# A change to a kernel

A Trainium2 kernel in Tile. Each change is traced through the code before it is run; then its result is given, and at the end why.

## The inputs

From the reference program:

~~~python
D_MODEL = 1024
BATCH = 1
SEQ = 512
DEPTH = 1
CHUNK = 64
N_HEADS = 16
N_KV_HEADS = 4
HEAD_DIM = 64
WINDOW = 128
WINDOW_CHUNKS = WINDOW // CHUNK
N_BUCKETS = 32
MAX_DISTANCE = 128
LRU_WIDTH = D_MODEL
LRU_BLOCKS = 16
LRU_BLOCK = LRU_WIDTH // LRU_BLOCKS
CONV_WIDTH = 4
LRU_C = 8.0
D_FF = 2816
RMS_EPS = 1e-6
Q_W = N_HEADS * HEAD_DIM
KV_W = N_KV_HEADS * HEAD_DIM
IN_W = Q_W + 2 * KV_W + 2 * LRU_WIDTH
N_BRANCHES = 2
NEG_INF = -1e30
kernel_name = "hybrid_rglru_swa_sink_macaron"
_drawn_inputs = setup_inputs
def setup_inputs(seed: int = 0) -> dict:
    key = jax.random.key(seed)
    ks = jax.random.split(key, 32)
    f32 = jnp.float32
    L, D = DEPTH, D_MODEL
    def nrm(k, shape, scale):
        return jax.random.normal(k, shape, f32) * scale
    def gain(k):
        return 1.0 + 0.05 * jax.random.normal(k, (L, D), f32)
    a0 = jax.random.uniform(ks[10], (L, LRU_WIDTH), f32, 0.9, 0.999)
    return {
        "x": jax.random.normal(ks[0], (BATCH, SEQ, D), f32),
        "ffn1_pre_g": gain(ks[1]),
        "ffn1_w1": nrm(ks[2], (L, D, D_FF), D ** -0.5),
        "ffn1_w3": nrm(ks[3], (L, D, D_FF), D ** -0.5),
        "ffn1_w2": nrm(ks[4], (L, D_FF, D), D_FF ** -0.5),
        "ffn1_post_g": gain(ks[5]),
        "mix_pre_g": gain(ks[6]),
        "w_in": nrm(ks[7], (L, D, IN_W), D ** -0.5),
        "conv_w": nrm(ks[8], (L, CONV_WIDTH, LRU_WIDTH), CONV_WIDTH ** -0.5),
        "conv_b": nrm(ks[9], (L, LRU_WIDTH), 0.02),
        "rg_a_w": nrm(ks[11], (L, LRU_BLOCKS, LRU_BLOCK, LRU_BLOCK), LRU_BLOCK ** -0.5),
        "rg_a_b": nrm(ks[12], (L, LRU_WIDTH), 0.1),
        "rg_x_w": nrm(ks[13], (L, LRU_BLOCKS, LRU_BLOCK, LRU_BLOCK), LRU_BLOCK ** -0.5),
        "rg_x_b": nrm(ks[14], (L, LRU_WIDTH), 0.1),
        "lru_lambda": jnp.log(a0) - jnp.log1p(-a0),
        "w_lru_out": nrm(ks[15], (L, LRU_WIDTH, D), LRU_WIDTH ** -0.5),
        "attn_sinks": nrm(ks[16], (L, N_HEADS), 0.5),
        "rel_bias": nrm(ks[17], (N_BUCKETS, N_HEADS), 0.5),
        "w_attn_out": nrm(ks[18], (L, Q_W, D), Q_W ** -0.5),
        "w_gate": nrm(ks[19], (L, D, N_BRANCHES * D), D ** -0.5),
        "b_gate": nrm(ks[20], (L, N_BRANCHES * D), 0.1),
        "w_o": nrm(ks[21], (L, D, D), D ** -0.5),
        "mix_post_g": gain(ks[22]),
        "ffn2_pre_g": gain(ks[23]),
        "ffn2_w1": nrm(ks[24], (L, D, D_FF), D ** -0.5),
        "ffn2_w3": nrm(ks[25], (L, D, D_FF), D ** -0.5),
        "ffn2_w2": nrm(ks[26], (L, D_FF, D), D_FF ** -0.5),
        "ffn2_post_g": gain(ks[27]),
    }
def setup_inputs(seed=0):
    import zlib
    import numpy as np
    out = dict(_drawn_inputs(seed))
    spreads = {}
    factors = {'rg_a_b': 3.773, 'attn_sinks': 8.0, 'ffn2_post_g': 3.935}
    for name, (base, spread) in spreads.items():
        noise = np.random.default_rng([zlib.crc32(name.encode()), seed]).standard_normal(out[name].shape)
        drawn = base * np.exp(spread * noise) if base else spread * noise
        out[name] = __import__('jax').numpy.asarray(drawn.astype(out[name].dtype))
    for name, factor in factors.items():
        out[name] = (out[name] * factor).astype(out[name].dtype)
    return out
~~~

## The kernel

This version passes the check below. Parts that the changes do not touch are left out, as marked.

~~~python
from contextlib import ExitStack
import numpy as np
import concourse.bass as bass
import concourse.tile as tile
from concourse import mybir
from concourse._compat import with_exitstack
from concourse.masks import make_identity
F32 = mybir.dt.float32
F32R = mybir.dt.float32r
AF = mybir.ActivationFunctionType
ALU = mybir.AluOpType
P = 128
# ... lines 13 to 40 left out
def hybrid_layer(ctx: ExitStack, tc: tile.TileContext, a: dict, out: bass.AP):
# ... lines 42 to 45 left out
    sb = ctx.enter_context(tc.tile_pool(name="sb", bufs=NSLOT))
    pp = ctx.enter_context(tc.tile_pool(name="pp", bufs=8, space=bass.MemoryType.PSUM))
    uid = [0]
    def slot(shape, dt=F32, name="s"):
        uid[0] += 1
        return sb.tile(shape, dt, tag="slot", name=f"{name}_{uid[0]}")
    def bank(name="ps"):
# ... lines 53 to 78 left out
    paired = set()
# ... lines 80 to 104 left out
    raws, pairs = {}, {}
    loaded = set()
# ... lines 107 to 116 left out
    def split_dma(r, src, shape=(P, D), hi=None):
        lo = slot(list(shape), F32R, name="wlo")
        if hi is None:
# ... lines 120 to 124 left out
    def split_to(n):
        while st["split"] < min(n, len(order)) and st["split"] not in paired:
# ... lines 127 to 129 left out
            if order[k] in BY_DMA:
                nm, i = order[k]
                pairs[k] = split_dma(r, a[nm][i * P : (i + 1) * P, :])
            else:
# ... lines 134 to 140 left out
                pairs[k] = (hi, lo)
            st["split"] += 1
    def get(nm, i, ahead=2, rawahead=3):
        k = st["get"]
        assert order[k] == (nm, i), (order[k], nm, i)
        dma_to(k + 1 + ahead)
        split_to(k + 1 + ahead)
        dma_to(st["split"] + rawahead)
        st["get"] += 1
        return pairs.pop(k)
# ... lines 151 to 155 left out
    def point(flush=False):
        now[0] += 1
        while True:
            first = min((d[0] for d in due), default=None)
            if first is None or (first > now[0] and not flush):
# ... lines 161 to 167 left out
    def mm_feat(ps, w, c0=0, c1=SEQ, xh=None, xl=None, ks=range(KT)):
        wh, wl = w
        for k in ks:
            s = slice(k * P, (k + 1) * P)
            h_ = uT[:, 0, k, c0:c1] if xh is None else xh[k][:, c0:c1]
            l_ = uT[:, 1, k, c0:c1] if xl is None else xl[k][:, c0:c1]
# ... lines 174 to 178 left out
    def unit(nm, i, **kw):
        w = get(nm, i)
        ps = bank("f")
# ... lines 182 to 217 left out
    def post_norm(acc, t, gpost, scale, dst, after=None, last=False, eps=D * EPS, mid=None, part=None, ns=(0, 1)):
# ... lines 219 to 223 left out
        for j, n in enumerate(ns):
            c, x, o = cs[n], acc[n], part and part[n]
            if o is not None:
# ... lines 227 to 243 left out
    def norms(acc, t, gpost, scale, gpre, spill, eps, mid=None, part=None):
# ... lines 245 to 248 left out
        def half(n, c):
# ... lines 250 to 253 left out
        post_norm(acc, t, gpost, scale * NEWT, h[t], half, eps=eps, mid=mid, part=part)
# ... lines 255 to 262 left out
    def transpose_mm(hg):
        banks = []
        for half in range(2):
            ps = bank("tr")
            for k in range(4):
                kk = half * 4 + k
# ... lines 269 to 271 left out
    def transpose_out(banks, t, xf=None, parts=(0, 1)):
        c = slice(t * P, (t + 1) * P)
        for half, ps in enumerate(banks):
            ks = slice(half * 4, half * 4 + 4)
# ... lines 276 to 282 left out
    def transpose_xf(banks, t, xf, halves=(0, 1)):
        for half in halves:
            ps = banks[half]
            v = ps.rearrange("p (k c) -> p k c", k=4)
            act.activation(xf[half, t // 2][:, :, (t % 2) * P : (t % 2 + 1) * P], v, AF.Copy)
    def tok_gemm(nm, xs, n, R, gpost_name, scale, gpre_name, first, x_to=None, xf=None, spill=False, then=None, eps=None, pre=None):
        F = n - R
        acc = {}
        w = {}
        def accs(t):
            if t not in acc:
                acc[t] = [bank("acc"), bank("acc")]
            return acc[t]
        x_to = x_to or (lambda k: None)
        if pre:
            pre.run()
            acc.update(pre.accs)
        else:
            both = min(2, F)
            for k in range(both):
                x_to(k + 1)
                w[k] = get(nm, k, ahead=both - k + 1)
            for tt in ((0, 1), (2, 3)):
                for k in range(both):
                    for t in tt:
                        mm_tok(accs(t), xs[k], t, w[k], k == 0, False)
                        if t % 2:
                            point()
            for k in range(both, F):
                x_to(k + 2)
                w[k] = get(nm, k, ahead=2 + (R - 2) * (k + 1) // F)
                for t in range(NT):
                    mm_tok(accs(t), xs[k], t, w[k], k == 0, False)
# ... lines 316 to 319 left out
        for i, k in enumerate(tail):
            x_to(F + i + 1)
            w[k] = get(nm, k, ahead=max(0, len(tail) - 1 - i), rawahead=2)
# ... lines 323 to 327 left out
        ep = lambda t: D * EPS if eps is None else eps[:, t : t + 1]
        split_to(st["get"] + len(first))
        dma_to(st["split"] + 2)
        for t in range(NT):
            for n_ in range(2):
                for k in tail:
                    new = k == tail[0] and (t > 1 and n_ == 1 if pre else k == 0)
                    mm_tok(accs(t), xs[k], t, w[k], new, k == tail[-1], (n_,), bool(pre))
# ... lines 336 to 344 left out
                trs[t - 1] = transpose_mm(us[t - 1])
            if t == NT - 2:
                transpose_out(trs[t - 1], t - 1)
            us[t] = norms(acc[t], t, gpost, scale, gpre, spill, ep(t), part=pre and pre.part(t))
            if t == 1:
                transpose_out(trs[t - 1], t - 1, xf)
        if not gpre_name:
            return
        t = NT - 1
        ws, bs = [], []
        def start(ks=range(KT)):
            i = len(bs)
            ws.append(get(*first[i], ahead=len(first) - 1 - i, rawahead=2))
            bs.append(bank("f"))
            if i < len(first) - 1:
                mm_feat(bs[i], ws[i], 0, 256, ks=ks)
        def between():
            transpose_out(trs[t - 1], t - 1, parts=(0,))
            transpose_xf(trs[t - 2], t - 2, xf, (0,))
        start(range(3))
        trs[t - 1] = transpose_mm(us[t - 1])
        mm_feat(bs[0], ws[0], 0, 256, ks=range(3, KT))
        us[t] = norms(acc[t], t, gpost, scale, gpre, spill, ep(t), between, pre and pre.part(t))
        transpose_out(trs[t - 1], t - 1, parts=(1,))
        transpose_xf(trs[t - 2], t - 2, xf, (1,))
        start()
        start(range(1))
        trs[t] = transpose_mm(us[t])
        transpose_out(trs[t], t)
        transpose_xf(trs[t - 1], t - 1, xf)
        transpose_xf(trs[t], t, xf)
        if then:
            then()
        k0, k1 = range(KT // 2), range(KT // 2, KT)
        mm_feat(bs[2], ws[2], 0, 256, ks=k0[1:])
        start()
        get_ahead()
        mm_feat(bs[0], ws[0], 256, 512)
        mm_feat(bs[1], ws[1], 256, 512)
        mm_feat(bs[2], ws[2], 256, 512, ks=k0)
        mm_feat(bs[2], ws[2], ks=k1)
        mm_feat(bs[3], ws[3])
        return bs
    def get_ahead():
        split_to(st["get"] + 2)
        dma_to(st["split"] + 3)
    def silu_mul(ps1, ps3, t=None, out=None):
        t = t or slot([P, 2, SEQ], name="sw")
        act.activation(t[:, 0, :], ps1, AF.Silu)
        out = t[:, 1, :] if out is None else out
        dve.tensor_tensor(out=out, in0=ps3, in1=t[:, 0, :], op=ALU.mult)
        return out
    class Hidden:
        def __init__(self, seq):
            self.seq, self.f, self.t, self.done, self.eo = seq, {}, {}, 0, {}
        def place(self, f, own=None):
            if f in self.seq:
                return own
            g = f // 4
            if g not in self.eo:
                self.eo[g] = [slot([P, 2, SEQ], name="hEO") for _ in range(2)]
            return self.eo[g][f % 2][:, f // 2 % 2, :]
        def to(self, n):
            while self.done < min(n, len(self.seq)) and self.seq[self.done] in self.f:
                k = self.seq[self.done]
                hT = slot([P, 2, SEQ], F32R, name="hT")
                split2(hT[:, 0, :], hT[:, 1, :], self.f.pop(k))
                self.t[k] = hT
                self.done += 1
        def __getitem__(self, k):
            return self.t[k]
    class Halves:
        OPERANDS = {"m1": ("b11", 0, 0), "m2": ("b21", 1, 0), "m5": ("b12", 0, 1), "m6": ("b22", 0, 0), "m7": ("b11", 0, 1),
                    "m3": ("b22", 1, 0), "m4": ("b21", 1, 1)}
        BANK = {"m1": "bu", "m6": "bu", "m7": "bu", "m4": "bu", "m5": "bx", "m3": "bx", "m2": "bc"}
        def __init__(self, nm, hid, hooks, gs, names):
            self.nm, self.hid, self.hooks, self.gs, self.names = nm, hid, hooks, gs, names
            self.G = G = len(gs)
            self.loads = [(b, i) for bs in (("b11", "b12"), ("b22", "b21")) for i in range(G) for b in bs]
            if G > 4:
# ... lines 425 to 431 stand in the diff
            return bass.AP(tensor=src.tensor, offset=src.offset + row * D + 512 * (int(b[2]) - 1), ap=[[D, P], [2 * P * D, 2], [1, 512]])
        def load(self, n):
            while self.loaded < min(n, len(self.loads)):
                b, i = self.loads[self.loaded]
                self.raw[b, i] = slot([P, 2, 512], name=f"raw_{self.nm}")
                sp.dma_start(out=self.raw[b, i], in_=self.src(b, i))
                self.loaded += 1
        def x(self, i, odd, half):
            return self.hid.eo[self.gs[i]][odd][:, :, half * 256 : half * 256 + 256]
        def T(self, o, p, q, i):
            dve.tensor_tensor(out=self.raw[o, i], in0=self.raw[p, i], in1=self.raw[q, i], op=ALU.subtract)
        def S(self, o, p, q, i, op=ALU.subtract):
            dve.tensor_tensor(out=self.x(i, *o), in0=self.x(i, *p), in1=self.x(i, *q), op=op)
# ... lines 445 to 454 stand in the diff
                self.S((0, 0), (0, 1), (0, 0), i)
            elif m == "m2":
                if i >= T2_EARLY:
                    self.t2(i)
                self.T("b11", "b22", "b11", i)
                self.S((1, 0), (1, 0), (0, 0), i)
            elif m == "m6":
                self.S((0, 1), (1, 1), (0, 0), i)
                if self.G > 4:
                    self.T("b21", "b21", "b22", i)
                    del self.raw["b22", i]
            elif m == "m7":
                if self.G == 4:
                    self.T("b21", "b21", "b22", i)
                    del self.raw["b22", i]
# ... lines 470 to 482 stand in the diff
                lo = slot([P, 2, 512], F32R, name="wlo")
                if u < U_SLOTS:
                    xs = slot([P, 2, 2, 256], F32R, name="hx")
                else:
                    xs = uT[:, :, (u + 1) % 8, :].rearrange("p e (j c) -> p e j c", j=2)
                if again:
                    split2(hi, lo, self.cast.pop(i))
                elif m == "m3":
                    act.activation(lo, f32(hi), AF.Copy, scale=-1.0)
                    pool.dma_start(out=lo, in_=self.src(b, i), accum_op=ALU.add)
                else:
                    src = self.raw[b, i]
                    act.activation(hi, src, AF.Copy)
# ... lines 496 to 502 stand in the diff
                        dve.tensor_tensor(out=lo, in0=src, in1=f32(hi), op=ALU.subtract)
                split2(xs[:, 0, :, :], xs[:, 1, :, :], self.x(i, odd, half))
                self.ops[u] = hi, lo, xs
                if self.cast_at <= u < self.cast_at + G:
                    n = u - self.cast_at
                    if G > 4:
                        self.cast[n] = slot([P, 2, 512], name=f"raw_{self.nm}")
                        sp.dma_start(out=self.cast[n], in_=self.src("b22", n))
                    else:
                        self.cast[n] = slot([P, 2, 512], F32R, name="whi")
                        pool.dma_start(out=self.cast[n], in_=self.src("b22", n))
                self.sums(m, i)
        def unit(self, u, ts=(0, 1)):
            m, i = self.names[u // self.G], u % self.G
            key = self.BANK[m]
            start = key not in self.bank
            if start:
                self.bank[key] = [bank("hw") for _ in range(2)]
            hi, lo, xs = self.ops[u]
            if ts[-1] == 1:
                del self.ops[u]
            for j in range(2):
                for t in ts:
                    ps, c = self.bank[key][t], slice(t * P, (t + 1) * P)
                    pe.matmul(ps, xs[:, 0, j, c], hi[:, j, :], start=start and j == 0, stop=False, skip_group_check=True)
                    pe.matmul(ps, xs[:, 0, j, c], lo[:, j, :], start=False, stop=False, skip_group_check=True)
                    pe.matmul(ps, xs[:, 1, j, c], hi[:, j, :], start=False, stop=i == self.G - 1, skip_group_check=True)
        def out(self, m):
            k, b = {"m1": ("q1", "bu"), "m5": ("q5", "bx"), "m6": ("u", "bu"), "m7": ("q5", "bu")}[m]
            if m != "m7":
                self.c[k] = slot([P, 2, 512], name="hc")
            for t, ps in enumerate(self.bank[b]):
                o = self.c[k][:, t, :]
                if m == "m7":
                    dve.tensor_tensor(out=o, in0=ps, in1=o, op=ALU.add)
                else:
                    act.activation(o, ps, AF.Copy)
        def part(self, t):
            if t < 2:
                return [self.c["q1"][:, t, :], self.c["u"][:, t, :]]
            return [None, self.c["q5"][:, t - 2, :]]
        def step(self, u, ts=(0, 1)):
            self.prep(u + LEAD)
            for fn in self.hooks.get(u, ()):
                fn()
            self.unit(u, ts)
            m = self.names[u // self.G]
            if u % self.G == self.G - 1 and m in ("m1", "m5", "m6", "m7"):
                later(0, lambda: self.out(m), 0)
            point()
        def run(self):
            for u in range(7 * self.G):
                self.step(u)
            self.hid.eo.clear()
            for t in range(NT):
                n0 = self.bank["bc" if t < 2 else "bu"][t % 2]
                self.accs[t] = [n0, self.bank["bx"][t] if t < 2 else bank("acc")]
            self.bank.clear()
    def blocks(nm, hid, pairs, late, h_src, gs, names, marks):
        hooks = {u: [] for u in range(7 * len(gs))}
        def tail_tile(n):
            hid.to(n + 1)
            split_to(st["get"] + n + 1)
        def h_back(t):
            h[t] = slot([P, D], name="h")
            sp.dma_start(out=h[t], in_=h_src(t))
        for at_, fn in zip(marks, (lambda n: dma_to(st["get"] + n + 1), tail_tile, h_back)):
            for n, u in enumerate(at_):
# ... lines 571 to 579 stand in the diff
        tail, G, w = list(hid.seq), half.G, {}
        gpost = []
        half.hooks[GPOST_AT].append(lambda: gpost.append(bcast(gpost_name)))
        for u in range(5 * G):
            half.step(u)
        for i, k in enumerate(tail):
            w[k] = get(nm, k, ahead=len(tail) - 1 - i, rawahead=0)
        acc = {t: [half.bank["bc"][t], half.bank["bx"][t]] for t in range(2)}
        def classical(t, n, new=False):
            for k in tail:
                mm_tok(acc[t], hid[k], t, w[k], new and k == tail[0], k == tail[-1], (n,), True)
        def norm(t, ns, last=False):
            o = slot([P, D], name="o")
            def store(nn, c):
                sp.dma_start(out=out[t * P : (t + 1) * P, c], in_=o[:, c])
            post_norm(acc[t], t, gpost[0], scale * NEWT, o, store, last, part=half.part(t), ns=ns)
        for t in range(2):
            for n in range(2):
                classical(t, n)
            half.prep(5 * G + LEAD + 1 + t)
            norm(t, (0, 1))
        for u in range(5 * G, 6 * G):
            half.step(u)
        for t in range(2, 4):
            acc[t] = [half.bank["bu"][t - 2], bank("acc")]
            classical(t, 1, True)
        for t in range(2, 4):
            for u in range(6 * G, 7 * G):
                half.step(u, (t - 2,))
            classical(t, 0)
            norm(t, (1, 0), t == 3)
    QH = 4 * P
    def mm_s(wa, x, ps, more=False, mark=True):
        wh, wl = wa
        for k in range(4):
            s = slice(k * P, (k + 1) * P)
            xh, xl = x(0, k), x(1, k)
            first = k == 0 and not more
            pe.matmul(ps, wh[:, s], xh, start=first, stop=False, skip_group_check=True)
            pe.matmul(ps, wl[:, s], xh, start=False, stop=False, skip_group_check=True)
            pe.matmul(ps, wh[:, s], xl, start=False, stop=k == 3, skip_group_check=True)
        if mark:
            point()
    class Pairs:
        def __init__(self, names, f0, f1, X, hid=None, R=None):
            self.R, self.more = R, None
            self.jobs = [(nm, f) for f in range(f0, f1, 2) for nm in names]
            self.na, self.X, self.hid = names[0], X, hid
            self.k0 = order.index((self.na, f0))
            self.w, self.c1, self.ready = {}, {}, set()
        def raws(self, m):
            k, more = self.k0 + 2 * len(self.jobs), max(0, m + 1 - len(self.jobs))
            dma_to(min(self.k0 + 2 * m + 2, k) + (0 if self.more else more))
            if self.more and more:
                self.more(more)
        def prep(self, m, i, eng=None):
            if m >= len(self.jobs) or (m, i) in self.ready:
                return
            self.ready.add((m, i))
            k = self.k0 + 2 * m
            if i == 0:
                if k not in loaded or k + 1 not in loaded:
                    self.raws(m)
                s12, s34 = slot([P, 2 * QH], name="S12"), slot([P, 2 * QH], name="S34")
                self.w[m] = {"r": (raws.pop(k), raws.pop(k + 1)), "s": (s12, s34)}
            W = self.w[m]
            (ra, rb), (s12, s34) = W["r"], W["s"]
            a11, a12, a21, a22 = ra[:, :QH], ra[:, QH:], rb[:, :QH], rb[:, QH:]
            def both(src, w=2 * QH):
                hi = slot([P, w], F32R, name="whi")
                lo = slot([P, w], F32R, name="wlo")
                split2(hi, lo, src)
                return hi, lo
            def halves(p, a, b):
                W[a] = p[0][:, :QH], p[1][:, :QH]
                W[b] = p[0][:, QH:], p[1][:, QH:]
            def sums34(e):
                e.tensor_tensor(out=s34[:, QH:], in0=a12, in1=s12[:, QH:], op=ALU.subtract)
                e.tensor_tensor(out=s34[:, :QH], in0=a11, in1=a21, op=ALU.subtract)
            if i == 0:
                e = eng or pool
                e.tensor_tensor(out=s12[:, :QH], in0=a21, in1=a22, op=ALU.add)
                e.tensor_tensor(out=s12[:, QH:], in0=s12[:, :QH], in1=a11, op=ALU.subtract)
                if self.R is None:
                    sums34(e)
            elif i == 1:
                halves(both(ra), "a11", "a12")
            elif i == 2:
                if self.R is not None:
                    sums34(dve)
                halves(both(s12), "s1", "s2")
            elif i == 3:
                halves(both(s34), "s3", "s4")
            elif i == 4:
                t = slot([P, 2, QH], F32R, name="w22")
                split2(t[:, 0, :], t[:, 1, :], a22)
                W["a22"] = t[:, 0, :], t[:, 1, :]
            if all((m, x) in self.ready for x in range(5)):
                del W["r"], W["s"]
        def run(self, tail, hooks={}):
            X = self.X
# ... lines 681 to 683 left out
            for n, (nm, f) in enumerate(self.jobs):
# ... lines 685 to 691 left out
                bu, bx, bc = (bank("c")[:, :256] for _ in range(3))
                at = lambda i: [f() for f in hooks.get((n, i), ())]
                mm_s(W["a11"], X["b11"], bu)
                act.activation(q1, bu, AF.Copy)
                at(1)
                mm_s(W["s1"], X["t1"], bx)
                act.activation(q5, bx, AF.Copy)
                at(2)
                if self.R is not None:
                    self.prep(n + 1, 1)
                silu = last() or silu
                self.prep(n + 1, 1)
                mm_s(W["s2"], X["t2"], bu, True)
                del W["s1"], W["s2"]
                act.activation(u, bu, AF.Copy)
                at(3)
                if n == len(self.jobs) - 1:
                    silu()
                    silu = lambda: None
                    if self.R is None:
                        tail()
                self.prep(n + 1, 2)
# ... lines 714 to 721 left out
                self.prep(n + 1, 3)
# ... lines 723 to 728 left out
                if n == len(self.jobs) - 1:
                    tail()
                    if self.R is not None:
# ... lines 732 to 739 left out
                self.prep(n + 1, 4)
                self.prep(n + 2, 0)
                self.raws(n + 3)
                def last(W=W, bu=bu, c=c, f=f, first=first):
                    mm_s(W.pop("a22"), X["t4"], bu, True)
                    if first and self.R is not None:
                        act.activation(c[:, 1, :256], bu, AF.Copy)
                        dve.tensor_tensor(out=c, in0=c, in1=self.R, op=ALU.mult)
# ... lines 748 to 756 left out
    class GeluPairs(Pairs):
        def run(self, scans, yh, yl, tail, between):
            X, end = self.X, len(self.jobs) - 1
# ... lines 760 to 764 left out
            for n, (nm, f) in enumerate(self.jobs):
# ... lines 766 to 769 left out
                bu, bx, bc = (bank("c")[:, :256] for _ in range(3))
                mm_s(W["a11"], X["b11"], bu)
                act.activation(q1, bu, AF.Copy)
                mm_s(W["s1"], X["t1"], bx)
                act.activation(q5, bx, AF.Copy)
                self.prep(n + 1, 1)
# ... lines 776 to 780 left out
                self.prep(n + 1, 2)
# ... lines 782 to 784 left out
                if n < end:
# ... lines 786 to 789 left out
                self.prep(n + 1, 3)
                if n == end:
# ... lines 792 to 795 left out
                if n == end:
                    c11()
                gelu(c[:, 0, :])
                if n < end:
                    self.prep(n + 1, 4)
                    self.prep(n + 2, 0)
# ... lines 802 to 816 left out
    class GatePairs(Pairs):
        def run(self, gz, bias, tail):
            X, end = self.X, len(self.jobs) - 1
# ... lines 820 to 822 left out
            for n, (nm, f) in enumerate(self.jobs):
# ... lines 824 to 827 left out
                bu, bx, bc = (bank("c")[:, :256] for _ in range(3))
                def gate(ps, i, c0, c1, c=c, f=f):
                    act.activation(c[:, i, c0:c1], ps, AF.Tanh, scale=0.5, bias=bias(f + i))
                mm_s(W["a11"], X["b11"], bu)
                act.activation(q1, bu, AF.Copy)
                mm_s(W["s1"], X["t1"], bx, mark=False)
                act.activation(q5, bx, AF.Copy)
                self.prep(n + 1, 1)
# ... lines 836 to 840 left out
                if n < end:
                    c11()
                mm_s(W["s2"], X["t2"], bu, True)
                del W["s1"], W["s2"]
                act.activation(u, bu, AF.Copy)
                self.prep(n + 1, 2)
                mm_s(W["s4"], X["b22"], bx, True)
                dve.tensor_tensor(out=c[:, 0, 256:], in0=bx, in1=u, op=ALU.add)
                self.prep(n + 1, 3)
                if n == end:
# ... lines 851 to 855 left out
                if n == end:
                    c11()
                gate(c[:, 0, :], 0, 0, SEQ)
                if n < end:
                    self.prep(n + 1, 4)
                    self.prep(n + 2, 0)
# ... lines 862 to 881 left out
    psw = bank("w")
# ... lines 883 to 911 left out
    ps = [bank("f") for _ in range(NS)]
# ... lines 913 to 938 left out
    def t_sum(n):
        tg[n] = slot([P, 4, 256], name="T")
# ... lines 941 to 960 left out
    def factor():
        psr = bank("r")
# ... lines 963 to 979 left out
    def bias_rows():
        pse = bank("e")
# ... lines 982 to 1034 left out
    def single(nm, i, ahead):
        w = get(nm, i, ahead=ahead)
        ps.append(bank("f"))
# ... lines 1038 to 1059 left out
    X1.update((b, uview(*q)) for b, q in (("b11", (0, 0)), ("b21", (1, 0)), ("b22", (1, 1))))
    P_ = pairs_a.prep
# ... lines 1062 to 1076 left out
    for u, ahead in zip(order[NS : 2 * NC1], [1] * (2 * NC1 - NS - 1) + [0]):
        single(*u, ahead)
# ... lines 1079 to 1081 left out
    late = {(0, 1): [lambda: keep(2 * NC1 - 1)], (1, 1): [bias_in], (2, 3): [bias_parts], (3, 1): [bias_rows]}
    for i in range(P // 16):
        late[4 + i, 1] = [lambda i=i: bias_spread(i)]
    late[12, 1], late[13, 1] = [softplus_exp], [softplus_ratio]
    late[13, 3], late[14, 2] = [lambda: softplus_terms((13, 11, 9))], [lambda: softplus_terms((7, 5))]
    late[15, 2], late[16, 2] = [lambda: softplus_terms((3, 1))], [softplus_out]
    h.clear()
    half = blocks("w2a", hid, pairs_a, late, lambda t: a["x"][t * P : (t + 1) * P, :], GS_A, NAMES_A, MARKS_A)
    X1 = pairs_a = late = None
    for fn, at_ in zip((gate_kept, silu_kept, swiglu_kept), KEPT_AT):
        for f, u in zip(range(NG, NC1), at_):
            half.hooks[u].insert(0, lambda f=f, fn=fn: fn(f))
    xf = {(hh, th): slot([P, 4, 256], name="xf") for hh in range(2) for th in range(2)}
    bs = tok_gemm(
        "w2a", hid, FT, len(TAIL_A), "ffn1_post_g", 0.5, "mix_pre_g", [("xr", i) for i in range(4)], xf=xf, spill=True, eps=veps, pre=half)
    half = None
# ... lines 1098 to 1123 left out
    def rg_gates(i):
# ... lines 1125 to 1144 left out
        def products():
            for p in two:
                p["ps"] = bank("r"), bank("i")
# ... lines 1148 to 1170 left out
    X3 = {"b11": uview(0, 0), "b21": uview(1, 0), "b22": uview(1, 1)}
# ... lines 1172 to 1190 left out
    for n, (key, o_) in enumerate((("t1", (0, 0)), ("t3", (0, 1)), ("t2", (1, 1)), ("t4", (1, 0)))):
        later(T_AT[0][n], lambda key=key, o_=o_: t_hi(key, xf[o_]), 3)
        later(T_AT[1][n], lambda key=key, o_=o_: t_lo(key, xf.pop(o_)), 3)
    for i, p in enumerate(PREP_AT):
        later(p, lambda i=i: pairs_g.prep(0, i), 3)
    later(PREP_1, lambda: pairs_g.prep(1, 0), 3)
# ... lines 1197 to 1237 left out
    for t in range(NT):
        ps = bank("v")
# ... lines 1240 to 1263 left out
    spills = {1: ("t1", "t2"), 2: ("t3", "t4")}
# ... lines 1265 to 1269 left out
    BT, OH, OL, at = {}, {}, {}, {}
# ... lines 1271 to 1277 left out
    def att_s(g, j):
# ... lines 1279 to 1285 left out
        for hp in range(2):
            ps = bank("s")
# ... lines 1288 to 1315 left out
    def att_t(g, j):
# ... lines 1317 to 1320 left out
        pss = [bank("pt") for _ in kts]
# ... lines 1322 to 1329 left out
    def att_o(g, j, PH, PL, kts):
# ... lines 1331 to 1333 left out
        ps = bank("o")
# ... lines 1335 to 1365 left out
    X4 = {"b11": uview(0, 0), "b21": uview(1, 0), "b22": uview(1, 1)}
    pairs_m = GatePairs(("wg",), WGP, 16, X4)
    for i, p in GP_AT:
        later(p, lambda i=i: pairs_m.prep(0, i), 4)
# ... lines 1370 to 1375 left out
    for nm, i in att_units:
        w = w_first or get(nm, i)
        w_first = None
        ps = bank("f")
# ... lines 1380 to 1394 left out
    mg = []
    def mg_out(i, ps):
        t = gz[4 + i // 2][:, i % 2, :]
        dve.scalar_tensor_tensor(out=t, in0=t, scalar=1.0, in1=ps, op0=ALU.add, op1=ALU.mult)
        dve.tensor_tensor(out=t, in0=t, in1=gz[i // 2][:, i % 2, :], op=ALU.add)
        m = slot([P, 2, SEQ], F32R, name="mg")
        act.activation(m[:, 0, :], t, AF.Copy, scale=0.5)
        dve.scalar_tensor_tensor(out=m[:, 1, :], in0=t, scalar=0.5, in1=f32(m[:, 0, :]), op0=ALU.mult, op1=ALU.subtract)
        mg.append(m)
    hid, tn = Hidden(TAIL_B), []
    X2 = {"b11": uview(0, 0), "b21": uview(1, 0), "b22": uview(1, 1)}
    pairs_b = Pairs(("w1b", "w3b"), NC2, FT, X2, hid)
    dma_one(pairs_b.k0)
    dma_one(pairs_b.k0 + 1)
    for i, at_ in enumerate((2, 5, 7, 9, 11)):
        later(at_, lambda i=i: pairs_b.prep(0, i))
    for i in range(8):
        if i:
            w = get("wao", i)
        ps = bank("f")
        mm_feat(ps, w, xh=xh, xl=xl)
        later(1, lambda i=i, ps=ps: mg_out(i, ps))
    del xh, xl, OH, OL, KS, QS, BT
    h_load([h_scr[t] for t in range(NT)])
    xf = {(hh, th): slot([P, 4, 256], name="xf") for hh in range(2) for th in range(2)}
    def operands():
        act.activation(small(4, "tiny")[:, 0:1], vec[:, 0:1], AF.Silu)
        t = [slot([P, 4, 256], name="T") for _ in range(4)]
        tn.extend(t)
        dve.tensor_tensor(out=t[0], in0=xf[0, 1], in1=xf[0, 0], op=ALU.subtract)
        X2["t1"] = to_slots(t[0])
        dve.tensor_tensor(out=t[1], in0=xf[1, 1], in1=t[0], op=ALU.subtract)
        X2["t2"] = to_slots(t[1])
        pool.tensor_tensor(out=t[2], in0=xf[1, 1], in1=xf[0, 1], op=ALU.subtract)
        pairs_b.prep(1, 0)
    bs = tok_gemm(
        "wo", mg, KT, RO, "mix_post_g", 1.0, "ffn2_pre_g",
        [("w1b", 0), ("w3b", 0), ("w1b", 1), ("w3b", 1)], xf=xf, spill=True, then=operands)
    dve.tensor_tensor(out=tn[3], in0=xf[1, 0], in1=tn[1], op=ALU.subtract)
    xf.clear()
    hid.f[0] = silu_mul(bs[0], bs[1], out=hid.place(0))
    X2["t3"] = to_slots(tn[2])
    hid.f[1] = silu_mul(bs[2], bs[3], out=hid.place(1))
    del bs
    late = {(0, 1): [lambda: X2.update(t4=to_uT(tn[3], 0, 1)), tn.clear]}
    pairs_b.prep(1, 1)
    half = blocks("w2b", hid, pairs_b, late, lambda t: h_scr[t], GS_B, NAMES_B, MARKS_B)
    X2 = pairs_b = None
    last_gemm("w2b", hid, half, "ffn2_post_g", 0.5)
CONV_AT = (0, 1, 2, 4, 5, 6, 8, 10)
RG_AT = (3, 5, 7, 9, 11, 13, 15, 17)
WARM = 18
ATT_STEP = 2.2
ATT_LAG = (1, 1, 4, 1, 3, 1)
RG_LAG = 2
DECAY_AT = (9, 10, 13, 14, 17, 18, 21, 22)
SCAN_AT = (23,) * 8
SCAN_LAG = (1, 2, 3, 4, 5, 6, 7, 8)
T_AT = (3, 4, 5, 6), (4, 5, 6, 7)
RAW_AT = (18, 27)
PREP_AT = (22, 27, 29, 31, 33)
PREP_1 = 30
NSLOT = 42
WGP = 14
GP_AT = ((0, 36), (1, 38), (2, 39), (3, 40), (4, 42))
GRAW_AT = (29, 30)
TB_AT = (34, 35, 36, 37)
BY_DMA = {("wg", i) for i in range(2)}
BY_POOL = {("wg", i) for i in range(2, 8)} | {("wk", 0), ("wk", 1)}
TAIL_A = (0, 1, 20, 21, 2, 3)
KEPT_AT = (18, 19), (21, 22), (22, 23)
LEAD = 5
U_SLOTS = 4
LOAD_PAIRS = (0, 4, 6, 8)
GS_A = (1, 2, 3, 4)
NAMES_A = ("m1", "m5", "m2", "m6", "m7", "m3", "m4")
MARKS_A = (14, 16, 18, 20, 22, 24), (16, 18, 20, 22, 24, 26), (24, 25, 26, 27)
TAIL_B = (20, 21)
GS_B = (0, 1, 2, 3, 4)
NAMES_B = ("m1", "m5", "m2", "m6", "m3", "m7", "m4")
# ... lines 1475 to 1481 stand in the diff
NC2 = 2
def _cols(w):
    k, f = w.shape
    return np.ascontiguousarray(w.reshape(k // P, P, f // P, P).transpose(2, 1, 0, 3)).reshape(-1, k)
def _chan(v):
    return v.reshape(-1, P).T
def kernel(**inputs):
    import concourse.bacc as _bacc
    from concourse.bass_utils import run_bass_kernel_spmd as _run
    i = {k: np.asarray(v) for k, v in inputs.items()}
    x = i["x"].reshape(SEQ, D)
    w_in = i["w_in"][0]
    wv = w_in[:, 1280:1536].reshape(2, 4, P, 256).transpose(0, 2, 1, 3).reshape(2 * P, D)
    vec = np.concatenate(
        [
            _chan(i["conv_w"][0]), _chan(i["conv_b"][0]), _chan(i["rg_a_b"][0]), _chan(i["rg_x_b"][0]),
            _chan(i["lru_lambda"][0]), _chan(i["b_gate"][0]), _chan(i["ffn1_pre_g"][0]),
            np.broadcast_to(i["attn_sinks"][0], (P, N_HEADS)),
        ],
        axis=1,
    )
    host = {
        "x": x, "xT": x.T, "vec": vec, "onehot": _onehot(), "rel_bias": i["rel_bias"],
        "w1a": _cols(i["ffn1_w1"][0]), "w3a": _cols(i["ffn1_w3"][0]), "w2a": i["ffn1_w2"][0],
        "wq": _cols(w_in[:, :1024]), "wk": _cols(w_in[:, 1024:1280]), "wv": wv,
        "xr": _cols(w_in[:, 1536:2560]), "xg": _cols(w_in[:, 2560:]),
        "rg_a_w": i["rg_a_w"][0], "rg_x_w": i["rg_x_w"][0],
        "lru": _cols(i["w_lru_out"][0]), "wao": _cols(i["w_attn_out"][0]), "wg": _cols(i["w_gate"][0]),
        "wo": i["w_o"][0],
        "w1b": _cols(i["ffn2_w1"][0]), "w3b": _cols(i["ffn2_w3"][0]), "w2b": i["ffn2_w2"][0],
        "ffn1_post_g": i["ffn1_post_g"][0], "mix_pre_g": i["mix_pre_g"][0], "mix_post_g": i["mix_post_g"][0],
        "ffn2_pre_g": i["ffn2_pre_g"][0], "ffn2_post_g": i["ffn2_post_g"][0],
    }
    nc = _bacc.Bacc("TRN2", target_bir_lowering=False, num_devices=1)
    arrays, aps = {}, {}
    for name, v in host.items():
        v = np.ascontiguousarray(v)
        arrays[f"in_{name}_dram"] = v
        aps[name] = nc.dram_tensor(f"in_{name}_dram", v.shape, mybir.dt.from_np(v.dtype), kind="ExternalInput").ap()
    out = nc.dram_tensor("out_0_dram", (SEQ, D), F32, kind="ExternalOutput").ap()
    with tile.TileContext(nc) as tc:
        with tc.manual_schedule():
            hybrid_layer(tc, aps, out)
    r = _run(nc, [arrays], core_ids=[0])
    return r.results[0]["out_0_dram"].reshape(1, SEQ, D)
~~~

## The check

Each version is built for the chip and then run in the instruction-level simulator with its race detector on. The run must end, and the outputs must be finite and agree with the reference within bounds. A version can fail by a data race, a semaphore race, a deadlock, NaN or inf, wrong values, a read of memory that it has not written, or a refusal by the build. The simulator fills memory that was never written with NaN and refuses most reads of bytes that still belong to an earlier tile. Tile gives a tile its slot at its first write; tiles of one tag take their slots in the order in which the code first writes them, while other ready work may be reordered; a deadlock over slots is found when the kernel is built.

## Change 1, to the kernel above

~~~diff
--- before.py
+++ after.py
@@ -425,7 +425,7 @@
                 self.loads[2 * G :] = [(b, i) for b in ("b22", "b21") for i in range(G)]
             self.cast_at = names.index("m3") * G - 5
             self.raw, self.ops, self.loaded, self.ready = {}, {}, 0, 0
-            self.bank, self.c, self.accs, self.cast = {}, {}, {}, {}
+            self.bank, self.c, self.accs, self.cast, self.did = {}, {}, {}, {}, set()
         def src(self, b, i):
             src = a[self.nm]
             row = (4 * self.gs[i] + int(b[1]) - 1) * P
@@ -445,10 +445,18 @@
         def t2(self, i):
             self.T("b22", "b22", "b12", i)
             del self.raw["b12", i]
+        def t1(self, i):
+            if ("t", i) not in self.did:
+                self.did.add(("t", i))
+                self.T("b12", "b12", "b11", i)
+        def s1(self, i):
+            if ("s", i) not in self.did:
+                self.did.add(("s", i))
+                self.S((0, 1), (0, 1), (1, 1), i, ALU.add)
         def sums(self, m, i):
             if m == "m1":
-                self.T("b12", "b12", "b11", i)
-                self.S((0, 1), (0, 1), (1, 1), i, ALU.add)
+                self.t1(i)
+                self.s1(i)
             elif m == "m5":
                 if i < T2_EARLY:
                     self.t2(i)
@@ -470,13 +478,14 @@
                 del self.raw["b11", i]
             elif m == "m4":
                 del self.raw["b21", i]
-        def prep(self, n):
+        def prep(self, n, load=True):
             G = self.G
             while self.ready < min(n, 7 * G):
                 u = self.ready
                 self.ready += 1
                 m, i = self.names[u // G], u % G
-                self.load(min(4 * G, 2 * G + 1 + u))
+                if load:
+                    self.load(min(4 * G, 2 * G + 1 + u))
                 b, odd, half = self.OPERANDS[m]
                 again = m == "m3" and G > 4
                 hi = self.cast.pop(i) if m == "m3" and not again else slot([P, 2, 512], F32R, name="whi")
@@ -496,7 +505,7 @@
                     if m == "m2":
                         act.activation(lo, src, AF.Copy, scale=-1.0)
                         pool.dma_start(out=lo, in_=self.src(b, i), accum_op=ALU.add)
-                    elif m == "m6" and i >= self.G - M6_DMA * (G > 4):
+                    elif m == "m4" and G > 4:
                         act.activation(lo, f32(hi), AF.Copy, scale=-1.0)
                         pool.dma_start(out=lo, in_=src, accum_op=ALU.add)
                     else:
@@ -571,9 +580,14 @@
                 hooks[u].append(lambda n=n, fn=fn: fn(n))
         half = Halves(nm, hid, hooks, gs, names)
         pairs.more = lambda n: half.load(LOAD_PAIRS[n])
-        ahead = lambda: half.prep(half.ready + 1)
+        ahead = lambda: half.prep(min(half.ready + 1, U_SLOTS))
         end = len(pairs.jobs) - 1
         late[end, 1], late[end, 2 if pairs.R is None else 3] = [ahead], [ahead]
+        if pairs.R is None:
+            late[end - 3, 1] = [lambda: half.load(4)]
+            late[end - 2, 1] = [lambda i=i: half.s1(i) for i in range(len(gs) - 1)] + [lambda: half.t1(0)]
+            late[end - 1, 1] = [lambda: half.t1(1)]
+            late[end - 1, 2] = [lambda: half.prep(1, False)]
         pairs.run(ahead, late)
         return half
     def last_gemm(nm, hid, half, gpost_name, scale):
@@ -1475,7 +1489,6 @@
 MARKS_B = (17, 18), (20, 22), (21, 22, 27, 29)
 GPOST_AT = 22
 T2_EARLY = 3
-M6_DMA = 3
 RO = 6
 NC1 = 4
 NG = 2
~~~

### Trace

1. The hunks in order.
 - `Halves.__init__` gains the set `did`.
 - New `t1` and `s1` guard the two in-place sums of `m1`; `sums` calls them. They touch `raw["b12", i]` and the `eo` tiles.
 - `prep(n, load=True)` can skip `self.load`. Tag `slot`.
 - The accumulate DMA for `lo` moves from some `m6` units to every `m4` unit with G > 4.
 - `ahead` is capped at `U_SLOTS` = 4. For `R is None`, four hooks are added: `load(4)` at end-3, `s1`/`t1(0)` at end-2, `t1(1)` and `prep(1, False)` at end-1.
 - `M6_DMA` goes. It was read only on the replaced line among those printed.

2. Which call takes the new hooks? `pairs_b = Pairs(("w1b", "w3b"), NC2, FT, X2, hid)` leaves R as None. `GS_B` gives G = 5. `TAIL_B = (20, 21)` with the group layout puts f = 0..19 in groups 0..4 and makes FT 22. Jobs run f = 2, 4, .., 20 with two names: 20 jobs, end = 19. The hooks sit at (16,1), (17,1), (18,1), (18,2). `late` for B holds only (0,1), so no key is overwritten.

3. Does `s1(i)` read complete hidden values at (17,1)? i runs 0..3, so f up to 15. f = 14 is jobs 12 and 13; its last product runs in job 14. Group 4, with f = 18 from jobs 16 and 17, is excluded by `range(len(gs) - 1)`. Group 0 has f = 0, 1 from `hid.place` and f = 2, 3 from jobs 0, 1. Closed for the four groups.

4. Does an early `s1` or `t1` spoil `m1`? `m1` takes ("b11", 0, 0). `s1` writes x(0,1) and `t1` writes b12, so neither operand changes. `did` stops a second addition when `sums` comes by. `load(4)` brings b11 and b12 for i = 0, 1, so `t1(0)`, `t1(1)` and `prep(1, False)` read loaded tiles. The order among readers and writers of these tiles is tracked by the tile framework.

5. The `m4` branch. hi is written by `act.activation(hi, src, AF.Copy)`, lo becomes -hi, then `pool.dma_start(out=lo, in_=src, accum_op=ALU.add)` adds the raw b21. The DMA page of the Trainium skill ties accumulation to GpSimd, which is the issuer. Source and destination are SBUF, as in the removed `m6` form. `sums("m4")` only does `del self.raw["b21", i]`, and release follows the DMA's read. For G = 5, `T("b21","b21","b22")` was done in `m6`, and `m6` precedes `m4` in `NAMES_B`. lo = src - hi, as on the DVE path. Closed.

6. Slots. Each tile here is 4 KiB per partition of tag `slot`, 42 in all. `prep(1, False)` takes hi, lo and xs at (18,2), so ready = 1 before job 19. In job 19, `ahead` at (19,1) makes ready 2, at (19,2) makes it 3, and the printed `if self.R is None: tail()` makes it 4. Before the change those three calls gave 1, 2, 3. The loads are `load(min(20, 11 + u))`: after that tail, u = 3 gives 14 raw tiles now, against 13 before at u = 2. The operands are 4 × 3 = 12 now, against 9. So four more slots are requested at the same point.

7. Is there room for four? What must still be live at that tail of job 19, even after every product before it has finished:
 - `eo`: 5 groups × 2 = 10, needed for the half products.
 - raw b11/b12 (10) and b22 (4): 14; `m1` frees none.
 - operands of units 0..3: 12, used only by `half.unit` later.
 - job 19's weights: s3/s4 2 (s4 is multiplied after `prep(n + 1, 2)` in the twin class; here that stretch is left out), a22 1 (used in the deferred `last`), and a11/a12 2 if the a12 product is not yet issued (lines left out).
 - `X2["t3"] = to_slots(tn[2])`: a hi and a lo, 2, read by the s3 product; t4 is in `uT`. The body of `to_slots` is left out; two 4 KiB planes is what hi and lo of a [P, 4, 256] tile need.
 - c of job 18 (w1b), kept for f = 20: 1.
 - the q1/q5/u storage: 1 if it is in a slot; its allocation is left out.
 Sum: 10 + 14 + 12 + 5 + 2 + 1 + 1 = 45. Without the two uncertain terms (a11/a12 and q) it is 42, with c of job 19 still to be placed if it is first written after the tail.

8. The same sum for the old code: 10 + 13 + 9 + 5 + 2 + 1 + 1 = 41, and c of job 19 makes 42. That agrees with `NSLOT = 42` and with a passing kernel, which supports the count.

9. Could the wait simply resolve? t1, t2, s1/s2 and job 18's a22 are freed by PE work issued before the tail, so requests at (19,1) and (19,2) can be delayed and then served. At the tail the remaining releases come from the s4, s3, a12 and a22 products. The products on `bx` may need the PSUM result to be moved into c first, and c is a `slot` tile written after the tail's tiles. Tiles of one tag are first written in code order, so c cannot overtake hi, lo and xs of unit 3. Unit 3's tiles wait for s3/s4 and t3 to be released; if those wait for the evacuation into c, c in turn waits behind unit 3. That would be a cycle.

10. Job 16 also carries four more raws from (16,1) while `raws(n + 3)` still brings weight pairs. A rough sum there (eo 10, t's 6, weights and raws about 16, c's about 4, plus 4) gives about 40, so it seems to fit. The cap at 4 keeps unit 4 from writing `uT` while X2's views are live; closed by `min(half.ready + 1, U_SLOTS)`.

11. Weighing. Values, ordering and operand legality close. The one fault is slot demand at the end of the pair products: four more than code that already appears to fill 42, with releases perhaps behind a later tile of the same tag. The left-out lines of `Pairs.run` (where q and c live, when a12 is used) and `to_slots` could loosen the count by a few, so it is not certain. The forecast is a slot deadlock found at the build; otherwise the version passes.

Verdict before the run: it deadlocks (chance of passing: 39 in 100).

### Result

The version passed the check.

## Why change 1 passed

A near version deadlocked:

~~~text
DeadlockException: Deadlock detected!
Tile raw_w2b_1974_10762 (needed by I-10763, InstDMACopy from kernel.py::437) is waiting for a slot of tag 'slot' of pool 'sb' (bufs=42); all of that tag's slots are held by cc_1936_10514, cc_1953_10638, ct_1952_10637, hEO_1629_8259, hEO_1630_8260, hEO_1696_8745, hEO_1697_8746, hEO_1762_9243, hEO_1763_9244, hEO_1828_9741, hEO_1829_9742, hEO_1894_10239, hEO_1895_10240, hx_1942_10547, hx_1965_10669, hx_1969_10691, hx_1973_10729, raw_w2b_1906_10274, raw_w2b_1907_10276, raw_w2b_1908_10278, raw_w2b_1909_10280, raw_w2b_1950_10633, raw_w2b_1951_10635, raw_w2b_1957_10655, raw_w2b_1958_10657, raw_w2b_19 [cut]
[cut]
~~~

From that version to this one:

~~~diff
--- before.py
+++ after.py
@@ -581,5 +581,5 @@
         half = Halves(nm, hid, hooks, gs, names)
         pairs.more = lambda n: half.load(LOAD_PAIRS[n])
-        ahead = lambda: half.prep(half.ready + 1)
+        ahead = lambda: half.prep(min(half.ready + 1, U_SLOTS))
         end = len(pairs.jobs) - 1
         late[end, 1], late[end, 2 if pairs.R is None else 3] = [ahead], [ahead]
~~~

The version holds at the end of the pair products, where the near version runs out of slots of tag `slot`. For the second stack `half.prep(1, False)` makes unit 0 one job early, so `ready` is 1 when job 19 begins. Four printed calls of `ahead` follow: two hooks, the `tail()` under `if self.R is None`, and the later `tail()`. With `min(half.ready + 1, U_SLOTS)` they give 2, 3, 4 and 4. The old code, with no early unit, gave 1, 2, 3, 4, so it also ended at four units.

Without the cap the fourth call prepares unit 4. Its first act is `self.load(min(4 * G, 2 * G + 1 + u))`, which raises `loaded` from 14 to 15. The near version's message fits this: four `hx` tiles hold slots, the last `hx_1973_10729`, and the next name, `raw_w2b_1974_10762`, waits for a slot; the `InstDMACopy` that needs it, from line 437, is the DMA in `load`. The holders `cc_1936_10514` and `cc_1953_10638` are likely pair results whose last use comes later in the code. The list is cut, so the exact cycle is likely, not shown.

The rule, that first writes of one tag keep code order and that the build finds a slot cycle, comes from the check's statement; the message shows the refusal. With the cap, `self.prep(u + LEAD)` at step 0 makes unit 4, after the pair run.

On a chip. No chip run of this version is shown, and a pass in the simulator leaves that open.

The trace in hindsight. Step 6 stopped at the third call of `ahead`. It missed the later printed `tail()` under `if n == len(self.jobs) - 1:`, which took the old count to 4. The change reaches four units one call sooner and does not end with more, so "four more slots" holds only up to that later `tail()`. Counting all four calls would have shown this, and that an uncapped fourth call gives 5.

Step 9 assumed that unit 3 cannot be placed. The near version makes the same requests up to unit 3, and its message lists `hx_1973_10729` as held. So the cycle of step 9 did not form. Step 9 also assumed job 19's c is first written after that tail, and the message does not settle this: `cc_1953_10638` is likely job 19's c and holds a slot at the fourth call, but its number gives the order of the `tile()` calls, not of first writes. The lines that would show which premise of the cycle is false are left out.

Step 8 took agreement with 42 as support, although two terms were guessed and the old code's fourth call was left out. Step 10 credited the cap only with protecting `uT`; it also stops the fifteenth raw load.

To carry over. When a change starts a prefetch earlier, count every later call that advances it, in the old and the new code, and compare the final counts. A cap that looks aimed at one buffer may be what keeps the slot count unchanged.
